# A change to a kernel

A Trainium2 kernel in raw Bass. Each change is traced through the code before it is run; then its result is given, and at the end why.

## The inputs

From the reference program:

~~~python
D_MODEL = 1024
BATCH = 1
SEQ = 256
DEPTH = 1
CHUNK = 64
MEM_LEN = 256
FOX_HEADS = 8
FOX_HEAD_DIM = 64
FOX_WIDTH = FOX_HEADS * FOX_HEAD_DIM
POOL_WIDTH = D_MODEL - FOX_WIDTH
POOL_WINDOWS = (2, 4, 8, 16)
POOL_GROUPS = len(POOL_WINDOWS)
POOL_GROUP_DIM = POOL_WIDTH // POOL_GROUPS
IN_COLS = 3 * FOX_WIDTH + POOL_WIDTH + FOX_HEADS
MEM_HEADS = 4
MEM_HEAD_DIM = 128
MEM_WIDTH = MEM_HEADS * MEM_HEAD_DIM
D_FF = ((-(-8 * D_MODEL // 3) + 255) // 256) * 256
Q_BLOCK = 128
EPS = 1e-6
DEPTH_2 = 2
N_A_LAYERS = DEPTH_2 // 2
N_B_LAYERS = DEPTH_2 - N_A_LAYERS
HEAD_DIM = 64
N_HEADS = D_MODEL // (2 * HEAD_DIM)
D_FF_2 = 2816
CONV_WIDTH = 3
NORM_EPS = 1e-6
_drawn_inputs = setup_inputs
def setup_inputs(seed=0):
    out = dict(first_inputs(seed))
    for name, value in second_inputs(seed + 1).items():
        if name != "x":
            out[name + "_2"] = value
    return out
def setup_inputs(seed=0):
    import zlib
    import numpy as np
    out = dict(_drawn_inputs(seed))
    spreads = {}
    factors = {'g_q_fox': 3.135,
     'g_k_fox': 3.151,
     'g_mem_q': 6.713,
     'g_mem_kv': 4.337,
     'g_q_mem': 6.553,
     'g_k_mem': 6.325,
     'g_ffn': 5.26,
     'kv_norm_g_2': 28.392,
     'attn_subln_g_2': 39.512,
     'norm_g_2': 6.601,
     'attn_lambda_2': 8.0}
    for name, (base, spread) in spreads.items():
        noise = np.random.default_rng([zlib.crc32(name.encode()), seed]).standard_normal(out[name].shape)
        drawn = base * np.exp(spread * noise) if base else spread * noise
        out[name] = __import__('jax').numpy.asarray(drawn.astype(out[name].dtype))
    for name, factor in factors.items():
        out[name] = (out[name] * factor).astype(out[name].dtype)
    return out
~~~

## The kernel

This version passes the check below. Parts that the changes do not touch are left out, as marked.

~~~python
import math
from contextlib import ExitStack
import numpy as np
import concourse.bass as bass
from concourse import mybir
F32 = mybir.dt.float32
F32R = mybir.dt.float32r
ALU = mybir.AluOpType
ACT = mybir.ActivationFunctionType
AX = mybir.AxisListType
P = 128
S = 256
# ... lines 13 to 15 left out
HALF = 512
# ... lines 17 to 21 left out
WINDOWS = (2, 4, 8, 16)
# ... lines 23 to 44 left out
ST = {n: i for i, n in enumerate(["h0", "mem", "h1", "h2", "h3", "y0", "h4", "y1", "h5", "y2", "h6", "y3",
                                  "h7", "y4", "h8", "y5"])}
MEAN = {n: 4.0 if n in ("y0", "y2", "y3", "y5") else 1.0 for n in ST}
H_UP = {n: i for i, n in enumerate(["mq", "ffn0", "ffn1", "cin", "ffn2", "ffn3", "q", "ffn4", "out"])}
# ... lines 49 to 57 left out
def build(nc, a, out):
# ... lines 59 to 62 left out
    with ctx:
        def sb(name, shape, dt=F32):
            return ctx.enter_context(nc.sbuf_tensor(name, shape, dt))
        def sem(name):
            return ctx.enter_context(nc.semaphore(name))
# ... lines 68 to 74 left out
        Z = sb("Z", [P, TOKS, 4 * HALF])
# ... lines 76 to 103 left out
        cnt16 = sb("cnt16", [P, 4, 16])
        wpool = sb("wpool", [P, 4, P])
        wf = sb("wf", [P, KD, FOX_H])
        wfhi = sb("wf_hi", [P, KD, FOX_H], F32R)
        wflo = sb("wf_lo", [P, KD, FOX_H], F32R)
        bf = sb("b_forget", [P, FOX_H])
        lamp = sb("lamp", [P, 4, DIFF_DH])
        lam4 = sb("lam4", [P, 4])
        SS = sb("row_squares", [P, len(ST), TOKS, 2])
        SV = sb("row_var", [P, len(ST), TOKS])
        RS = sb("row_rstd", [P, len(ST), TOKS])
        HS = sb("head_squares", [P, 5, 16])
        HV = sb("head_var", [P, 5, 16])
        HR = sb("head_rstd", [P, 5, 16])
        mhalf = sb("minus_half", [P, 16])
        fl = sb("forget", [P, 4, 16])
        cn = sb("cum_nat", [P, TOKS, FOX_H])
        fT = sb("forget_T", [FOX_H, S])
        logf = sb("log_f", [P, TOKS, CK])
        cT = sb("cum_T", [CK, S], F32R)
        nmax = sb("neg_max", [P, 32])
        lsum = sb("exp_sum", [P, 32])
        epsl = sb("eps_sum2", [P, 16])
        linv = sb("exp_inv", [P, 32])
        scores = [work[:, 384 * i:384 * i + 384] for i in range(4)]
        probs = [work[:, 1536 + 384 * i:1920 + 384 * i] for i in range(4)]
        pT = [work[:, 3072 + 512 * i:3584 + 512 * i] for i in range(2)]
        gate = work[:, 0:512].rearrange("p (t c) -> p t c", t=2)
        actn = work[:, 512:1024].rearrange("p (t c) -> p t c", t=2)
        uT = work[:, 1024:1024 + 4 * (S + 2)].rearrange("p (k t) -> p k t", k=4)
        convx = QT
        qz_g = [QT[:, :, :].rearrange("p (c m) t -> p m c t", m=2),
                Z[:, :, 0:D].rearrange("p m (c t) -> p m c t", c=4)]
        mprobs = [work[:, 512 * i:512 * i + 512] for i in range(4)]
        PAD = 8
        pool_rows = Z[:, :, 0:2 * (PAD + S)].rearrange("p t (g c) -> p t g c", g=2)
# ... lines 140 to 145 stand in the diff
        conv_places = [Z[:, :, 0:512], Z[:, :, 512:1024], Z[:, :, 1024:1536], Z[:, :, 1536:2048],
                       nat[:, :, 0:512], nat[:, :, 512:1024]]
        k_nat = [Z[:, :, 0:512], Z[:, :, 512:1024]]
        q_nat = [Z[:, :, 1024:1536], Z[:, :, 1536:2048]]
        B = [ctx.enter_context(nc.psum_tensor(f"B{i}", [P, HALF], F32)) for i in range(6)]
        T = [ctx.enter_context(nc.psum_tensor(f"T{i}", [P, HALF], F32)) for i in range(2)]
        PAIR = [(B[0], B[1]), (B[2], B[3]), (B[4], B[5])]
        TURN = [T[0], T[1], B[4], B[5]]
        TURN_LATE = [T[0], T[1], B[2], B[3]]
        def turn_banks(name):
            return TURN_LATE if name == "ffn4" else TURN
        GU = PAIR[2]
        FILL = PAIR[1]
        OUTP = (PAIR[1], PAIR[0])
        AO = (PAIR[0], PAIR[2])
        w_loaded = [sem(f"w_loaded{s}") for s in range(RING)]
        w_hi, w_lo, w_used = sem("w_hi_written"), sem("w_lo_written"), sem("w_unit_used")
        in_mem = [sem(f"mem_tok{t}_in") for t in range(TOKS)]
        in_x = [sem(f"x_tok{t}_in") for t in range(TOKS)]
        in_id, in_small, in_const = sem("ident_in"), sem("small_in"), sem("const_in")
        in_gain, in_xgain = sem("gain_rows_in"), sem("mix_gain_row_in")
        gain_T, gain_ok = sem("gains_turned"), sem("gains_ready")
        post_in = sem("post_gain_in")
        mem_t, mem_hi, mem_lo = sem("mem_chunks_turned"), sem("mem_T_hi_written"), sem("mem_T_lo_written")
        mix_t, mix_hi, mix_lo = sem("fox_out_turned"), sem("fox_T_hi_written"), sem("fox_T_lo_written")
        pool_hi, pool_lo = sem("pool_T_hi_written"), sem("pool_T_lo_written")
        fill_tok0 = sem("fill_group_tok0_done")
        t_done, xt_hi, xt_lo = sem("chunk_turned"), sem("xt_hi_written"), sem("xt_lo_written")
        ssq, rstd = sem("row_squares_summed"), sem("row_rstd_ready")
        h_up = sem("h_part_updated")
        tok0_done = sem("sum_tok0_half_done")
        mq_tok0 = sem("memory_queries_tok0_done")
        ev_a, ev_d = sem("group_evacuated_tok0"), sem("group_evacuated_tok1")
        hn_sq, hn_sum, hn_r, hn_x = sem("head_squared"), sem("head_summed"), sem("head_rstd"), sem("head_normed")
        ht, ht_a, ht_d = sem("heads_turned"), sem("heads_T_bank0_out"), sem("heads_T_bank1_out")
        wf_hi_s, wf_lo_s = sem("wf_hi_written"), sem("wf_lo_written")
        f_done, f_raw, f_out = sem("f_product"), sem("f_product_out"), sem("f_logit_out")
        f_act, f_log = sem("f_exp_ln"), sem("f_log_ready")
        c_done, c_out, c_hi = sem("cumsum_done"), sem("cumsum_out"), sem("cumsum_hi_written")
# ... lines 185 to 190 stand in the diff
        at_o, at_a = sem("attention_out"), sem("diff_probs_ready")
        pads_ok = sem("pool_pads_zero")
        alibi_ok = sem("alibi_ready")
        eps_l = sem("eps_sum2_ready")
        kv_t, kv_hi, kv_lo = sem("kv_chunks_turned"), sem("kv_T_hi_written"), sem("kv_T_lo_written")
        q_t, q_hi, q_lo = sem("q_chunks_turned"), sem("q_T_hi_written"), sem("q_T_lo_written")
        ao_t, ao_hi, ao_lo = sem("head_pair_turned"), sem("head_pair_T_hi_written"), sem("head_pair_T_lo_written")
        qz_ok = sem("query_halves_zeroed")
        lam_ok = sem("lambda_ready")
        gate_ok, act_ok, act_t, act_hi, act_lo = (sem("gate_ready"), sem("act_ready"), sem("act_turned"),
                                                  sem("act_hi_written"), sem("act_lo_written"))
        conv_p, conv_t, conv_u, conv_c, conv_x = (sem("conv_product_ready"), sem("conv_turned"), sem("conv_u_out"),
                                                  sem("conv_taps_summed"), sem("conv_x_ready"))
        dve_step, pool_step = sem("dve_step"), sem("pool_step")
        out_done = sem("out_written")
        block = ctx.enter_context(nc.Block())
        M_S, M_X, M_E, M_R = FOX_H, 2 * FOX_H, 2 * FOX_H, FOX_H
        D_S, D_X, D_E, D_R = M_S + MEM_H, M_X + MEM_H, M_E + 2 * MEM_H, M_R + MEM_H
        HT_QF, HT_KF, HT_KM, HT_QM, HT_KD, HT_QD = 0, 1, 2, 3, 4, 6
        FEED_U, FEED_B = (1, 2, 5, 6), (3, 4, 7, 8)
        EV_IN, EV_MEMKV, EV_CIN, EV_K, EV_Q0, EV_V0, EV_Q1, EV_V1 = 0, 4, 6, 12, 14, 15, 16, 17
        EV_P = EV_IN + 3
        SLOTS = ((2, 3), (3, 2), (3, 3), (3, 2), (3, 2), (3, 3), (3, 2), (3, 2))
        HN_D = 5
        FILL_Q, FILL_V = ((3, 3), (3, 4)), ((2, 3), (3, 3), (2, 2), (1, 0))
        @block.sync
        def _(sp):
            def load(u, slot, parts):
                if not (isinstance(u, int) and u < RING):
                    sp.wait_ge(w_lo, u - RING + 1)
                for dst, src in parts:
                    sp.dma_start(dst, src).then_inc(w_loaded[slot], 16)
            def k_unit(u, w, k0, col):
                v = w.rearrange("(k p) f -> p k f", p=P)
                r = raw[u % RING][:, :].rearrange("p (k c) -> p k c", k=4)
# ... lines 226 to 245 left out
            def k_groups(u0, w, cols):
                for g, col in enumerate(cols):
# ... lines 248 to 251 left out
            for n, (k0, col) in enumerate(((4, 0), (4, 512), (0, 0), (0, 512))):
# ... lines 253 to 267 left out
            for n, (k0, col) in enumerate(((0, 0), (0, 512), (4, 0), (4, 512))):
# ... lines 269 to 277 left out
        def _(pool):
            steps = [0]
            def link(ins):
                steps[0] += 1
                ins.then_inc(pool_step, 1)
                pool.wait_ge(pool_step, steps[0])
            for o, n in ((G_MEMKV, "g_mem_kv"), (G_MEMQ, "g_mem_q"), (G_FFN, "g_ffn")):
                pool.dma_start(grow2[o - G_ROWS1:o - G_ROWS1 + 8, :],
                               a[n][0].rearrange("(k c) -> k c", c=P)).then_inc(in_gain, 16)
            pool.dma_start(grow2[32:40, :], a["kv_norm_g_2"].rearrange("(k c) -> k c", c=P)).then_inc(in_gain, 16)
            pool.dma_start(grow2[40:44, :], a["pool_scale"][0].rearrange("(k c) -> k c", c=P)).then_inc(in_gain, 16)
            pool.dma_start(grow2[44:45, :], a["attn_subln_g_2"]).then_inc(in_gain, 16)
            for r, n in ((45, "g_q_fox"), (46, "g_k_fox")):
                for c in range(2):
                    pool.dma_start(grow2[r:r + 1, 64 * c:64 * c + 64], a[n]).then_inc(in_gain, 16)
            pool.dma_start(grow2[47:48, :], a["g_q_mem"]).then_inc(in_gain, 16)
            pool.dma_start(grow2[48:49, :], a["g_k_mem"]).then_inc(in_gain, 16)
            pool.dma_start(grow1[0:96, :], a["norm_g_2"].rearrange("l i (k c) -> (l i k) c", c=P)).then_inc(in_gain, 16)
            pool.dma_start(grow1[96:120, :], a["conv_k_2"].rearrange("l w (k c) -> (l w k) c", c=P))\
                .then_inc(in_gain, 16)
            pool.memset(logf[:, :, :], 0.0).then_inc(logf_0, 1)
            pool.memset(mhalf[:, :], -0.5).then_inc(pool_step, 1)
            steps[0] += 1
            pool.wait_ge(pool_step, steps[0])
            with nc.allow_non_contiguous_dma(reason="8 columns of w_in"):
                pool.dma_start(wf[:, :, :], a["w_in"][0].rearrange("(k p) f -> p k f", p=P)[:, :, 2048:2056])\
                    .then_inc(in_small, 16)
            pool.dma_start(bf[:, :], a["b_forget"][0].partition_broadcast(P)).then_inc(in_small, 16)
            pool.dma_start(wpool[:, :, :], a["w_pool"][0].rearrange("g c d -> c g d")).then_inc(in_small, 16)
            pool.dma_start(lamp[:, :, :], a["attn_lambda_2"][0].partition_broadcast(P)).then_inc(in_small, 16)
            for dst, name in ((tri, "c_tri"), (foxmask, "c_mask"), (dist, "c_dist"), (sel, "c_sel"), (cnt16, "c_cnt")):
                full = (slice(None),) * len(dst.shape)
                pool.dma_start(dst[full], a[name][full]).then_inc(in_const, 16)
            def post_gain(b, layer, i):
                pool.wait_ge(*((h_up, 4 * (3 + b - 1) + 4) if b else (py_done, 1)))
                pool.dma_start(gpost[:, :], a["norm_g_2"][layer, i].partition_broadcast(P)).then_inc(post_in, 16)
# ... lines 314 to 320 stand in the diff
                        dst = win[level % 2]
                        link(pool.tensor_tensor(dst[:, PAD:PAD + S], src[:, PAD:PAD + S], src[:, PAD - d:PAD + S - d],
                                                ALU.add))
                        src = dst
                    link(pool.tensor_scalar(wmean, src[:, PAD:PAD + S], 1.0 / w, 0.0, ALU.mult, ALU.add))
                    link(pool.tensor_tensor(wmean[:, 0:16], src[:, PAD:PAD + 16], cnt16[:, g, :], ALU.mult))
                    pool.tensor_tensor(mixT[:, g, :], wmean, poolT[g][:, PAD:PAD + S], ALU.subtract)\
                        .then_inc(mixed_ok, 1)
                    pool.wait_ge(mixed_ok, g + 1)
            def rsqrt(dst, var, src, scale, eps, done):
                link(pool.tensor_scalar(var, src, scale, eps, ALU.mult, ALU.add))
                pool.tensor_tensor(dst, var, mhalf[:, 0:dst.shape[1]], ALU.pow).then_inc(done, 1)
            def row_stat(name):
                s = ST[name]
                for t in range(TOKS):
                    pool.wait_ge(ssq, 4 * s + 2 * t + 2)
                    v = SV[:, s, t:t + 1]
                    link(pool.tensor_scalar(v, SS[:, s, t, 0:1], SS[:, s, t, 1:2], MEAN[name] * EPS, ALU.add, ALU.add))
                    pool.tensor_tensor(RS[:, s, t:t + 1], v, mhalf[:, 0:1], ALU.pow).then_inc(rstd, 1)
            def head_stat(n, count, dh, m=1.0):
                pool.wait_ge(hn_sum, n + 1)
                rsqrt(HR[:, n, 0:count], HV[:, n, 0:count], HS[:, n, 0:count], m / dh, m * EPS, hn_r)
            row_stat("h0")
            pool.wait_ge(in_const, 80)
            for g in range(2):
                pool.tensor_copy(selr[g], sel[:, 4 * g:4 * g + 4, :]).then_inc(sel_ok, 1)
            head_stat(0, TOKS * FOX_H, FOX_DH)
            head_stat(1, TOKS * FOX_H, FOX_DH)
            row_stat("mem")
            pool.wait_ge(ht, 2 * HT_KF + 2)
            pool.memset(pool_rows[:, :, :, 0:PAD], 0.0).then_inc(pads_ok, 1)
            windows()
            head_stat(2, TOKS * MEM_H, MEM_DH)
            row_stat("h1")
            for t in range(TOKS):
                c = slice(t * MEM_H, t * MEM_H + MEM_H)
                pool.wait_ge(hn_sum, 3 + t + 1)
                link(pool.tensor_scalar(HV[:, 3, c], HS[:, 3, c], 1.0 / MEM_DH, EPS, ALU.mult, ALU.add))
                link(pool.tensor_tensor(HV[:, 3, c], HV[:, 3, c], mhalf[:, 0:MEM_H], ALU.pow))
                pool.tensor_tensor(HR[:, 3, c], HV[:, 3, c], RS[:, ST["h1"], t:t + 1].to_broadcast([P, MEM_H]),
                                   ALU.mult).then_inc(hn_r, 1)
# ... lines 362 to 367 left out
            for n, g in enumerate((2, 4)):
                pool.wait_ge(ev_a, EV_CIN + g + 1)
                pool.wait_ge(ev_d, EV_CIN + g + 1)
                pool.tensor_tensor(conv_places[g - 1], conv_places[g - 1], conv_places[g], ALU.mult).then_inc(conv_p, 1)
# ... lines 372 to 385 left out
            for i in range(DIFF_H):
                pool.tensor_scalar(slopeI[i // 4][:, i % 4, :], ident[:, :], slopes[i], 0.0, ALU.mult, ALU.add)\
# ... lines 388 to 397 left out
            for p in range(4):
# ... lines 399 to 402 left out
                link(pool.tensor_tensor(e, l0, l0, ALU.mult))
                pool.tensor_scalar(epsl[:, c], epsl[:, c], SUB_M * EPS, 0.0, ALU.mult, ALU.add).then_inc(eps_l, 1)
# ... lines 405 to 411 left out
        def _(act):
# ... lines 413 to 432 left out
            def tok_squares(stat, src, t, waits):
                for half in range(2):
# ... lines 435 to 438 left out
                    act.activation(junk[:, :], src(t, half), ACT.Square, scale=math.sqrt(MEAN[stat] / D),
# ... lines 440 to 456 left out
            def evac(e, u_last, dst, pair, stat):
                act.wait_ge(w_used, u_last + 1)
                act.wait_ge(rstd, 2 * ST[stat] + 1)
                act.activation(dst, pair[0][:, :], ACT.Copy, scale=RS[:, ST[stat], 0:1]).then_inc(ev_a, 1)
            def head_square(n, src, e):
# ... lines 462 to 465 left out
                act.activation(SQ[:, :].rearrange("p (t c) -> p t c", t=2), src, ACT.Square).then_inc(hn_sq, 1)
            def heads_out(n, dst, gain_col=None, scale=1.0, bank=T[0]):
                act.wait_ge(ht, 2 * n + 1)
                g = scale if gain_col is None else gains[:, gain_col:gain_col + 1]
                act.activation(dst, bank[:, :].rearrange("p (c t) -> p c t", c=2), ACT.Copy, scale=g)\
# ... lines 471 to 480 left out
            def fill_evac(g, dst, stat):
                act.wait_ge(fill_tok0, g + 1)
                act.wait_ge(rstd, 2 * ST[stat] + 1)
                act.activation(dst, FILL[0][:, :], ACT.Copy, scale=RS[:, ST[stat], 0:1]).then_inc(ev_a, 1)
# ... lines 485 to 492 left out
            def probs_out(r0, i, cols, bank=None):
# ... lines 494 to 496 left out
                src = T[i % 2] if bank is None else bank
                act.activation(pT[i % 2][:, 0:cols], src[:, 0:cols], ACT.Copy).then_inc(at_c, 1)
            def causal_exp(x0, i, src):
                act.wait_ge(at_x, x0 + 2 * i + 2)
                for t, c0, c1 in ((0, 0, 128), (1, 128, 384)):
                    col = 2 * i + t
                    act.activation(probs[i % 4][:, c0:c1], src[:, c0:c1], ACT.Exp,
# ... lines 504 to 521 left out
            evac(EV_IN, 1, Z[:, 0, 0:512], PAIR[0], "h0")
            act.wait_ge(sel_ok, 2)
            head_square(0, Z[:, :, 0:512], EV_IN)
# ... lines 525 to 533 left out
            evac(EV_IN + 1, 3, Z[:, 0, 512:1024], PAIR[1], "h0")
            act.wait_ge(gain_ok, 6)
            fox_queries_out()
            head_square(1, Z[:, :, 512:1024], EV_IN + 1)
# ... lines 538 to 542 left out
            evac(EV_IN + 2, 5, Z[:, 0, 1536:2048], PAIR[2], "h0")
# ... lines 544 to 546 left out
            for i in range(FOX_H):
# ... lines 548 to 553 left out
                elif i == 1:
                    mem_round_hi(3)
                    fill_evac(0, Z[:, 0, 1024:1536], "h0")
                    split_at(9)
                elif i == 2:
# ... lines 559 to 561 left out
                    act.activation(pool_rows[:, 0, :, PAD:PAD + S], T[1][:, :].rearrange("p (c t) -> p c t", c=2), ACT.Copy)\
                        .then_inc(pt_out, 1)
# ... lines 564 to 668 left out
            def conv_u_out(p):
# ... lines 670 to 672 left out
                else:
                    act.wait_ge(pads_ok, 4)
# ... lines 675 to 792 left out
        def _(dve):
            steps = [0]
            def link(ins):
                steps[0] += 1
                ins.then_inc(dve_step, 1)
                dve.wait_ge(dve_step, steps[0])
            def split(u, slot):
                dve.wait_ge(w_hi, u + 1)
                dve.tensor_tensor(wlo[slot][:, :], raw[slot][:, :], whi[slot][:, :].bitcast(F32), ALU.subtract)\
# ... lines 802 to 806 left out
            def turned_lo(name, gain_cols, t, k0=0, k1=KD):
                for k in range(k0, min(k1, CHUNKS[name])):
# ... lines 809 to 812 left out
                    dve.scalar_tensor_tensor(out=xlo[:, k, x], in0=turn_banks(name)[k // 2][:, (k % 2) * P:(k % 2) * P + P],
                                             scalar=gains[:, g:g + 1], in1=xhi[:, k, x].bitcast(F32),
                                             op0=ALU.mult, op1=ALU.subtract).then_inc(xt_lo, 1)
# ... lines 816 to 826 left out
            def evac(e, u_last, dst, pair, stat):
                dve.wait_ge(w_used, u_last + 1)
                dve.wait_ge(rstd, 2 * ST[stat] + 2)
                dve.tensor_scalar(dst, pair[1][:, :], RS[:, ST[stat], 1:2], None, ALU.mult).then_inc(ev_d, 1)
            def head_sum(n, heads, dh):
                dve.wait_ge(hn_sq, n + 1)
                dve.tensor_reduce(HS[:, n, 0:TOKS * heads], SQ[:, :].rearrange("p (h d) -> p h d", d=dh), AX.X, ALU.add)\
                    .then_inc(hn_sum, 1)
            def head_scale(n, x, heads, dh):
                dve.wait_ge(hn_r, n + 1)
                v = x.rearrange("p t (h d) -> p t h d", d=dh)
                for t in range(TOKS):
                    r = HR[:, n, t * heads:(t + 1) * heads].unsqueeze(2).to_broadcast([P, heads, dh])
                    dve.tensor_tensor(v[:, t], v[:, t], r, ALU.mult).then_inc(hn_x, 1)
            def heads_out(n, dst, gain_col=None, scale=1.0, bank=T[1]):
                dve.wait_ge(ht, 2 * n + 2)
                g = scale if gain_col is None else gains[:, gain_col:gain_col + 1]
                dve.tensor_scalar(dst, bank[:, :].rearrange("p (c t) -> p c t", c=2), g, None, ALU.mult)\
                    .then_inc(ht_d, 1)
            def h_update(reader, u_last, t, pairs=PAIR):
                for half in range(2):
                    dve.wait_ge(*((w_used, u_last + 1) if t else (tok0_done, 2 * H_UP[reader] + half + 1)))
                    part = h[:, t, half * HALF:half * HALF + HALF]
                    dve.tensor_tensor(part, part, pairs[half][t][:, :], ALU.add).then_inc(h_up, 1)
            def post_update(b, stat, reader, t, pairs=PAIR):
                if t == 0:
                    dve.wait_ge(post_in, 16 * (b + 1))
                else:
                    dve.wait_ge(h_up, h_ready(reader, 0, 1))
                for half in range(2):
                    c = slice(half * HALF, half * HALF + HALF)
                    dve.wait_ge(ssq, 4 * ST[stat] + 2 * t + half + 1)
                    ins = dve.tensor_tensor(tmp[:, half, :], pairs[half][t][:, :], gpost[:, c], ALU.mult)
                link(ins)
                dve.wait_ge(rstd, 2 * ST[stat] + t + 1)
                for half in range(2):
                    c = slice(half * HALF, half * HALF + HALF)
                    dve.scalar_tensor_tensor(out=h[:, t, c], in0=tmp[:, half, :], scalar=RS[:, ST[stat], t:t + 1],
                                             in1=h[:, t, c], op0=ALU.mult, op1=ALU.add).then_inc(h_up, 1)
            dve.memset(win[0], 0.0).then_inc(pads_ok, 1)
            dve.memset(win[1], 0.0).then_inc(pads_ok, 1)
            dve.memset(gains[:, G_ONE:G_ONE + 1], 1.0).then_inc(gain_ok, 1)
            dve.memset(qz_g[0][FOX_DH:P, 0], 0.0).then_inc(qz_ok, 1)
            dve.memset(qz_g[0][0:FOX_DH, 1], 0.0).then_inc(qz_ok, 1)
            dve.wait_ge(gain_T, 1)
            dve.tensor_copy(gains[:, G_MIX:G_MIX + 8], T[0][:, 0:8]).then_inc(gain_ok, 1)
            dve.wait_ge(gain_ok, 2)
            def mem_round_lo(r):
                t, k0 = r // 2, 4 * (r % 2)
                dve.wait_ge(mem_hi, 4 * r + 4)
                for j in range(4):
                    g, x = G_MEMKV + k0 + j, slice(t * P, t * P + P)
                    dve.scalar_tensor_tensor(out=ylo[:, k0 + j, x], in0=T[1][:, j * P:j * P + P],
                                             scalar=gains[:, g:g + 1], in1=yhi[:, k0 + j, x].bitcast(F32),
                                             op0=ALU.mult, op1=ALU.subtract).then_inc(mem_lo, 1)
            def fill_evac(unit, dst, stat):
# ... lines 883 to 888 stand in the diff
                    dve.tensor_reduce(nmax[:, col:col + 1], src[:, c0:c1], AX.X, ALU.max, negate=True)\
                        .then_inc(at_x, 1)
            def fox_max(i):
                dve.wait_ge(at_s, i + 1)
                if i >= 4:
                    dve.wait_ge(at_e, 2 * (i - 3))
                for t, c0, c1 in ((0, 0, 128), (1, 128, 384)):
                    dve.scalar_tensor_tensor(out=scores[i % 4][:, c0:c1], in0=B[i % 2][:, c0:c1],
                                             scalar=cn[:, t, i:i + 1], in1=foxmask[:, c0:c1], op0=ALU.add,
                                             op1=ALU.add).then_inc(at_m, 1)
                dve.wait_ge(at_m, 2 * i + 2)
                row_max(i, scores[i % 4])
            split_at(0)
            turned("x", lambda k: G_MIX + k, U_IN, late_split="between")
            dve.wait_ge(gain_T, 2)
            dve.tensor_copy(gains[:, 0:G_ROWS1], T[0][:, 0:G_ROWS1]).then_inc(gain_ok, 1)
            dve.tensor_copy(gains[:, G_ROWS1 + 8:G_ROWS1 + G_ROWS2], T[0][:, 136:128 + G_ROWS2]).then_inc(gain_ok, 1)
            dve.wait_ge(gain_ok, 4)
            for g, dh in ((G_QF, FOX_DH), (G_QM, MEM_DH)):
                dve.tensor_scalar(gains[:, g:g + 1], gains[:, g:g + 1], dh ** -0.5, None, ALU.mult).then_inc(gain_ok, 1)
            dve.wait_ge(gain_ok, 6)
            dve.wait_ge(wf_hi_s, 1)
            dve.tensor_tensor(wflo[:, :, :], wf[:, :, :], wfhi[:, :, :].bitcast(F32), ALU.subtract).then_inc(wf_lo_s, 1)
            split_at(3)
            evac(EV_IN, 1, Z[:, 1, 0:512], PAIR[0], "h0")
            head_sum(0, FOX_H, FOX_DH)
            for i in range(2):
                link(dve.tensor_tensor(work[:, 64 * i:64 * i + DIFF_DH], lamp[:, 2 * i, :], lamp[:, 2 * i + 1, :], ALU.mult))
                dve.reduce_sum(lam4[:, i:i + 1], work[:, 64 * i:64 * i + DIFF_DH], AX.X).then_inc(lam_ok, 1)
            split_at(4)
            head_scale(0, Z[:, :, 0:512], FOX_H, FOX_DH)
            dve.wait_ge(f_done, 2)
            f2 = fl[:, 0, :].rearrange("p (t c) -> p t c", t=2)
            for t in range(TOKS):
                dve.scalar_tensor_tensor(out=f2[:, t, :], in0=T[1][:, 8 * t:8 * t + 8], scalar=RS[:, ST["h0"], t:t + 1],
                                         in1=bf[:, :], op0=ALU.mult, op1=ALU.add).then_inc(f_out, 1)
            dve.wait_ge(f_out, 2)
            dve.scalar_tensor_tensor(out=fl[:, 1, :], in0=fl[:, 0, :], scalar=-1.0, in1=fl[:, 0, :], op0=ALU.mult,
# ... lines 927 to 929 left out
            dve.scalar_tensor_tensor(out=lam4[:, 0:1], in0=lam4[:, 3:4], scalar=-lambda_init, in1=lam4[:, 2:3],
                                     op0=ALU.add, op1=ALU.subtract).then_inc(lam_ok, 1)
            dve.wait_ge(f_act, 2)
            dve.wait_ge(logf_0, 1)
            for c in (0, 64):
                dve.scalar_tensor_tensor(out=logf[:, :, c:c + FOX_H], in0=f2, scalar=0.0,
                                         in1=fl[:, 3, :].rearrange("p (t c) -> p t c", t=2), op0=ALU.min,
                                         op1=ALU.subtract).then_inc(f_log, 1)
            evac(EV_IN + 1, 3, Z[:, 1, 512:1024], PAIR[1], "h0")
            dve.wait_ge(ht, 2 * HT_QF + 2)
            for m in range(2):
                r = slice(m * FOX_DH, m * FOX_DH + FOX_DH)
                ins = dve.tensor_scalar(qz_g[0][r, m, 2:4, :], T[1][r, :].rearrange("p (c t) -> p c t", c=2),
                                        gains[r, G_QF:G_QF + 1], None, ALU.mult)
            ins.then_inc(ht_d, 1)
            head_sum(1, FOX_H, FOX_DH)
            split_at(6)
            head_scale(1, Z[:, :, 512:1024], FOX_H, FOX_DH)
            mem_round_lo(0)
            split_at(7)
            dve.wait_ge(c_done, 1)
            dve.tensor_copy(cn[:, :, :], B[2][:, 0:16].rearrange("p (t c) -> p t c", t=2)).then_inc(c_out, 1)
            dve.wait_ge(c_hi, 1)
            low = slice(64, CK)
            dve.tensor_tensor(cT[low, :], B[3][low, 0:S], cT[low, :].bitcast(F32), ALU.subtract).then_inc(c_out, 1)
            evac(EV_IN + 2, 5, Z[:, 1, 1536:2048], PAIR[2], "h0")
            heads_out(HT_KF, KT[:, 2:4, :], G_KF)
            split_at(8)
            dve.wait_ge(in_const, 80)
            dve.wait_ge(c_out, 2)
            fox_max(0)
            fox_max(1)
            for i in range(FOX_H):
                if i == 0:
                    mem_round_lo(1)
                elif i == 1:
                    mem_round_lo(3)
                if i + 2 < FOX_H:
                    fox_max(i + 2)
                if i == 0:
                    mem_round_lo(2)
                elif i == 1:
                    fill_evac(U_IN + 7, Z[:, 1, 1024:1536], "h0")
                    split_at(9)
                elif i == 2:
                    split_at(10)
                elif i == 3:
                    split_at(11)
# ... lines 978 to 984 stand in the diff
                    head_sum(2, MEM_H, MEM_DH)
                elif i == 6:
                    split_at(13)
                    dve.wait_ge(pool_hi, 4)
                    for g in range(4):
                        dve.scalar_tensor_tensor(out=xlo[:, 4 + g, :], in0=B[g // 2][:, g % 2 * S:g % 2 * S + S],
                                                 scalar=gains[:, G_POOL + g:G_POOL + g + 1],
                                                 in1=xhi[:, 4 + g, :].bitcast(F32), op0=ALU.mult, op1=ALU.subtract)\
                            .then_inc(pool_lo, 1)
            fill_evac(U_MEMKV + 3, memV[:, 1, :], "mem")
            def values_out(e0, count, v0, heads, dh):
                dve.wait_ge(at_e, e0 + count)
                link(dve.reciprocal(linv[:, 0:count], lsum[:, 0:count]))
                dve.wait_ge(at_v, v0 + heads)
                r = linv[:, 0:count].rearrange("p (h t) -> p t h", t=2)
                for t in range(TOKS):
                    dve.tensor_tensor(nat[:, t, 0:HALF].rearrange("p (h d) -> p h d", d=dh),
                                      B[4 + t][:, :].rearrange("p (h d) -> p h d", d=dh),
                                      r[:, t].unsqueeze(2).to_broadcast([P, heads, dh]), ALU.mult).then_inc(at_o, 1)
            values_out(0, 16, 0, FOX_H, FOX_DH)
            head_scale(2, nat[:, :, HALF:D], MEM_H, MEM_DH)
            split_at(14)
            for t in range(TOKS):
                dve.wait_ge(mix_hi, t + 1)
                dve.tensor_tensor(xlo[:, 0:4, t * P:t * P + P], T[t][:, :].rearrange("p (k c) -> p k c", k=4),
                                  xhi[:, 0:4, t * P:t * P + P].bitcast(F32), ALU.subtract).then_inc(mix_lo, 1)
            heads_out(HT_KM, memKT[:, 2:4, :], G_KM, bank=B[5])
            split_at(15, 16)
            for t in range(TOKS):
                h_update("mq", U_OUT + 3, t, OUTP)
                turned_lo("mq", lambda k: G_MEMQ + k, t, 0, 4)
                if t == 0:
                    split_at(17)
                turned_lo("mq", lambda k: G_MEMQ + k, t, 4)
            for t in range(TOKS):
                c = slice(t * MEM_H, t * MEM_H + MEM_H)
                dve.wait_ge(hn_sq, 3 + t + 1)
                dve.tensor_reduce(HS[:, 3, c], SQ[:, t * HALF:t * HALF + HALF].rearrange("p (h d) -> p h d", d=MEM_DH),
                                  AX.X, ALU.add).then_inc(hn_sum, 1)
                dve.wait_ge(hn_r, 3 + t + 1)
                dve.tensor_tensor(Z[:, t, 0:HALF].rearrange("p (h d) -> p h d", d=MEM_DH),
                                  PAIR[0][t][:, :].rearrange("p (h d) -> p h d", d=MEM_DH),
                                  HR[:, 3, c].unsqueeze(2).to_broadcast([P, MEM_H, MEM_DH]), ALU.mult).then_inc(hn_x, 1)
            dve.wait_ge(ht, 2 * HT_QM + 2)
            dve.tensor_scalar(QT[:, 0:4, P:2 * P], T[1][:, :].rearrange("p (c t) -> p c t", c=4), gains[:, G_QM:G_QM + 1],
                              None, ALU.mult).then_inc(ht_d, 1)
# ... lines 1031 to 1039 left out
            def kv_round_lo(r):
                t, k0 = r // 2, 4 * (r % 2)
                dve.wait_ge(kv_hi, r + 1)
                for j in range(4):
                    g, x = G_KV + k0 + j, slice(t * P, t * P + P)
                    ins = dve.scalar_tensor_tensor(out=ylo[:, k0 + j, x], in0=T[1][:, j * P:j * P + P],
                                                   scalar=gains[:, g:g + 1], in1=yhi[:, k0 + j, x].bitcast(F32),
                                                   op0=ALU.mult, op1=ALU.subtract)
                ins.then_inc(kv_lo, 1)
            def ffn(f, stat, reader, gain, update=lambda t: None, late_split=None, kv=False):
# ... lines 1050 to 1052 left out
                def act_of(j, pair):
                    for t in range(TOKS):
                        dve.wait_ge(gate_ok, 2 * (FJ * f + j) + t + 1)
                        dve.scalar_tensor_tensor(out=actn[:, t, :], in0=pair[t][:, 256:512],
                                                 scalar=RS[:, ST[stat], t:t + 1], in1=gate[:, t, :],
                                                 op0=ALU.mult, op1=ALU.mult).then_inc(act_ok, 1)
                def act_out(j, hi=ahi[:, :], lo=alo[:, :]):
                    dve.wait_ge(act_hi, FJ * f + j + 1)
                    dve.tensor_tensor(lo, T[0][:, :], hi.bitcast(F32), ALU.subtract).then_inc(act_lo, 1)
# ... lines 1062 to 1092 left out
            def conv_taps(p):
                dve.wait_ge(conv_u, p + 1)
                for w in (1, 0):
                    for k in (2 * p, 2 * p + 1):
# ... lines 1097 to 1099 left out
                        ins = dve.scalar_tensor_tensor(out=convx[:, k, :], in0=uT[:, k % 4, w:w + S], scalar=g,
                                                       in1=convx[:, k, :], op0=ALU.mult, op1=ALU.add)
# ... lines 1102 to 1105 left out
            def conv_gate(p):
# ... lines 1107 to 1109 left out
                dve.tensor_tensor(x, T[p % 2][:, :].rearrange("p (k t) -> p k t", k=2), x, ALU.mult).then_inc(conv_x, 1)
            def conv_lo(p):
                k = slice(2 * p, 2 * p + 2)
                dve.wait_ge(xt_hi, XT["cout"] + 2 * p + 2)
                dve.tensor_tensor(xlo[:, k, :], convx[:, k, :], xhi[:, k, :].bitcast(F32), ALU.subtract)\
# ... lines 1115 to 1117 left out
            for g in (1, 2, 3):
                split_at(U_CIN + 2 * g + 2, U_CIN + 2 * g + 3)
                if g == 1:
                    dve.memset(uT[:, :, 0:2], 0.0).then_inc(pads_ok, 1)
# ... lines 1122 to 1143 left out
            def q_round_lo(j):
                dve.wait_ge(q_hi, j + 1)
                for c in range(2):
                    g = n2(1, 2) + 2 * j + c
                    ins = dve.scalar_tensor_tensor(out=xlo[:, 2 * j + c, :], in0=T[j % 2][:, c * S:c * S + S],
                                                   scalar=gains[:, g:g + 1], in1=xhi[:, 2 * j + c, :].bitcast(F32),
                                                   op0=ALU.mult, op1=ALU.subtract)
                ins.then_inc(q_lo, 1)
            def queries_out(g, bank):
                dve.wait_ge(ht, 2 * (HT_QD + g) + 2)
                dve.wait_ge(qz_ok, 2 * g + 4)
                for m in range(2):
                    r = slice(m * DIFF_DH, m * DIFF_DH + DIFF_DH)
                    ins = dve.tensor_scalar(qz_g[g][r, m, 2:4, :], bank[r, :].rearrange("p (c t) -> p c t", c=2),
                                            DIFF_DH ** -0.5, None, ALU.mult)
# ... lines 1159 to 1179 left out
            def combine(i):
# ... lines 1181 to 1183 left out
                link(dve.reciprocal(linv[:, l1], lsum[:, l1]))
                link(dve.scalar_tensor_tensor(out=linv[:, l0], in0=lsum[:, l0], scalar=lam4[:, 0:1], in1=linv[:, l1],
                                              op0=ALU.mult, op1=ALU.mult))
                for t, c0, c1 in ((0, 0, 128), (1, 128, 384)):
                    dve.scalar_tensor_tensor(out=p0[:, c0:c1], in0=p1[:, c0:c1],
                                             scalar=linv[:, 4 * i + t:4 * i + t + 1], in1=p0[:, c0:c1],
                                             op0=ALU.mult, op1=ALU.add).then_inc(at_a, 1)
            def o_sum(p):
                c = slice(4 * p, 4 * p + 4)
                dve.wait_ge(hn_sq, HN_D + p + 1)
                link(dve.tensor_reduce(HS[:, 4, c], osq[:, p % 2, :].rearrange("p (h d) -> p h d", d=2 * DIFF_DH), AX.X,
                                       ALU.add))
                dve.wait_ge(eps_l, p + 1)
                dve.scalar_tensor_tensor(out=HV[:, 4, c], in0=HS[:, 4, c], scalar=SUB_M / (2 * DIFF_DH),
                                         in1=epsl[:, c], op0=ALU.mult, op1=ALU.add).then_inc(hn_sum, 1)
            def o_norm(p):
                dve.wait_ge(hn_r, HN_D + p + 1)
                r = HR[:, 4, 4 * p:4 * p + 4].rearrange("p (t h) -> p t h", t=TOKS).unsqueeze(3)
                dve.tensor_tensor(nat[:, :, p * S:p * S + S].rearrange("p t (h d) -> p t h d", d=P),
                                  B[p][:, :].rearrange("p (t h d) -> p t h d", t=TOKS, d=P),
                                  r.to_broadcast([P, TOKS, 2, P]), ALU.mult).then_inc(at_o, 1)
            def heads_lo(p):
                dve.wait_ge(ao_hi, p + 1)
                x = slice(2 * p, 2 * p + 2)
                dve.scalar_tensor_tensor(out=xlo[:, x, :], in0=T[1][:, :].rearrange("p (c t) -> p c t", c=2),
                                         scalar=gains[:, G_SUB:G_SUB + 1], in1=xhi[:, x, :].bitcast(F32),
                                         op0=ALU.mult, op1=ALU.subtract).then_inc(ao_lo, 1)
# ... lines 1211 to 1255 left out
        def _(pe):
            def turn(name, t, j, src, waits):
# ... lines 1258 to 1261 left out
                for k in (2 * j, 2 * j + 1):
                    ins = pe.transpose(turn_banks(name)[j][:, (k % 2) * P:(k % 2) * P + P], src[:, t, k * P:k * P + P], ident[:, :])
# ... lines 1264 to 1280 left out
            def first_group(u, name, banks, src, waits, halves=False, tok0=None, turned=False, turn_at=(5, 7)):
                for j in range(0 if turned else 2 if halves else 4):
                    turn(name, 0, j, src, waits)
                for t in range(TOKS):
                    for k in range(KD):
# ... lines 1286 to 1293 left out
                        if halves and t == 0 and k == 3:
                            turn(name, 0, 2, src, waits)
                            turn(name, 0, 3, src, waits)
                        if t == 0 and k in turn_at:
                            turn(name, 1, 2 * turn_at.index(k), src, waits)
                            turn(name, 1, 2 * turn_at.index(k) + 1, src, waits)
# ... lines 1300 to 1314 left out
            def heads_turn(n, src, banks=T):
                for b in range(2):
                    for c in range(2):
                        for t in range(TOKS):
                            col = (2 * b + c) * P
                            ins = pe.transpose(banks[b][:, (2 * c + t) * P:(2 * c + t) * P + P],
                                               src[:, t, col:col + P], ident[:, :])
# ... lines 1322 to 1354 left out
            def causal_turn(i, src, done, bank=None):
                for b in range(3):
                    ins = pe.transpose((T[i % 2] if bank is None else bank)[:, b * P:b * P + P], src[:, b * P:b * P + P],
# ... lines 1358 to 1372 left out
            def fox_values(i):
                pe.wait_ge(at_c, i + 1)
                d = slice(64 * i, 64 * i + 64)
                causal_values(i, B[4][:, d], B[5][:, d], Z[:, :, 1536 + 64 * i:1600 + 64 * i])
            def pool_turn(b):
                for c in range(2):
                    for t in range(TOKS):
                        col = 1024 + (2 * b + c) * P
                        ins = pe.transpose(T[1][:, (2 * c + t) * P:(2 * c + t) * P + P], Z[:, t, col:col + P], ident[:, :])
# ... lines 1382 to 1404 left out
                    pe.wait_ge(f_raw, 1)
                    for t in range(TOKS):
                        ins = pe.transpose(T[1][:, 8 * t:8 * t + 8], fT[:, t * P:t * P + P], ident[0:FOX_H, 0:FOX_H])
                    ins.then_inc(f_done, 1)
                for t in range(TOKS):
                    ins = product(PAIR[1][t], (U_IN + 3) % RING, columns(k), k, t, False, k == KD - 1)
            ins.then_inc(w_used, 1)
            pe.wait_ge(f_out, 2)
            pe.wait_ge(hn_x, 2)
            heads_turn(HT_QF, Z[:, :, 0:512])
            k_unit(U_IN + 4, PAIR[2], 0)
            t_free_heads(HT_QF)
            mem_round(0)
            pe.wait_ge(f_log, 2)
            pe.wait_ge(in_const, 80)
            evacuated(EV_IN + 1)
            for t in range(TOKS):
                for j in range(t + 1):
                    pe.matmul(B[2][:, 8 * t:8 * t + 8], tri[:, j, t * P:t * P + P], logf[:, j, 0:FOX_H],
                              start=j == 0, stop=j == t)
            for j in range(TOKS):
                ins = pe.matmul(B[3][0:CK, 0:S], logf[:, j, :], tri[:, j, :], start=j == 0, stop=j == 1)
            ins.then_inc(c_done, 1)
            k_unit(U_IN + 5, PAIR[2], 4)
            pe.wait_ge(hn_x, 4)
            pe.wait_ge(mem_lo, 4)
            heads_turn(HT_KF, Z[:, :, 512:1024])
            fill(0, 3)
            pe.wait_ge(c_out, 2)
            pe.wait_ge(sel_ok, 2)
            evacuated(EV_IN)
            t_free_heads(HT_KF)
            fox_scores(0)
            fill(3, 5)
            fox_scores(1)
            fill(5, 6)
# ... lines 1441 to 1447 stand in the diff
                        ins = pe.matmul(B[g // 2][:, g % 2 * S:g % 2 * S + S], wpool[:, g, :], mixT[:, g, :], start=True,
                                        stop=True)
                    ins.then_inc(py_done, 1)
                n0, n1 = SLOTS[i]
                fill(done, done + n0)
                pe.wait_ge(at_e, 2 * i + 2)
                if i:
                    pe.wait_ge(at_c, i)
                causal_turn(i, probs[i % 4], at_r, T[0])
                if i == 0 or i == 1:
                    mem_round(2 * i + 1)
                if i == 2:
                    pe.wait_ge(mem_lo, 16)
                    evacuated(EV_P)
                    pool_turn(0)
                if i == 3:
                    pe.wait_ge(pt_out, 1)
                    pool_turn(1)
                if i + 2 < FOX_H:
                    fox_scores(i + 2)
                fill(done + n0, done + n0 + n1)
                done += n0 + n1
                if i == 0:
                    evacuated(EV_IN + 2)
                fox_values(i)
                if i == 0:
                    mem_round(2)
            def out_part(u, banks, t, k0):
                for k in range(k0, k0 + 4):
                    ins = product(banks[t], u % RING, columns(k), k, t, k == 4, k == 3)
                return ins
            pe.wait_ge(w_lo, U_OUT + 1)
            pe.wait_ge(pool_lo, 4)
            evacuated(EV_MEMKV + 1)
            out_part(U_OUT, OUTP[0], 0, 4)
            out_part(U_OUT, OUTP[0], 1, 4).then_inc(w_used, 1)
# ... lines 1484 to 1505 left out
            def turn_queries(t):
                for c in range(MEM_H):
                    ins = pe.transpose(T[t][:, c * P:c * P + P], Z[:, t, c * P:c * P + P], ident[:, :])
# ... lines 1509 to 1637 left out
            def conv_feed(p, is_b):
                if not is_b:
                    pe.wait_ge(conv_p, p // 2 + 1)
                    src = Z[:, :, 512:1024] if p < 2 else Z[:, :, 1536:2048]
                    if p >= 2:
                        pe.wait_ge(conv_x, p - 1)
                else:
                    evacuated(EV_CIN + (0 if p < 2 else 5))
                    src = Z[:, :, 0:512] if p < 2 else nat[:, :, 512:1024]
                    pe.wait_ge(conv_u, p + 1)
                for k in range(2):
                    c = (2 * p + k) % 4 * P
                    for t in range(TOKS):
                        ins = pe.transpose(T[p % 2][:, (2 * k + t) * P:(2 * k + t) * P + P], src[:, t, c:c + P],
# ... lines 1652 to 1857 left out
def constants():
# ... lines 1859 to 1867 left out
    cnt = np.stack([1.0 / np.minimum(np.arange(16) + 1, w) for w in WINDOWS]).astype(np.float32)
# ... lines 1869 to 1889 left out
~~~

## The check

Each version is built for the chip and then run in the instruction-level simulator with its race detector on. The run must end, and the outputs must be finite and agree with the reference within bounds. A version can fail by a data race, a semaphore race, a deadlock, NaN or inf, wrong values, a read of memory that it has not written, or a refusal by the build. The simulator fills memory that was never written with NaN and refuses most reads of bytes that still belong to an earlier tile.

## Change 1, to the kernel above

~~~diff
--- before.py
+++ after.py
@@ -140,6 +140,7 @@
         poolT = [pool_rows[:, g // 2, g % 2, :] for g in range(4)]
         kt_hi = KT[:, 4:8, :].rearrange("p c t -> p (c t)")
         win = [kt_hi[:, (PAD + S) * i:(PAD + S) * (i + 1)] for i in range(2)]
+        win16 = [Z[:, i, 2 * (PAD + S):3 * (PAD + S)] for i in range(2)]
         wmean = kt_hi[:, 2 * (PAD + S):2 * (PAD + S) + S]
         mixT = gpost[:, :].rearrange("p (g t) -> p g t", g=4)
         osq = Z[:, :, 2 * HALF:3 * HALF]
@@ -185,6 +186,7 @@
         logf_0, sel_ok = sem("log_f_zeroed"), sem("selectors_ready")
         pt_done, pt_out = sem("pool_turned"), sem("pool_T_out")
         mixed_ok, py_done = sem("pool_mixed"), sem("pool_product")
+        mixed16_ok, pads16_ok = sem("widest_window_mixed"), sem("widest_window_pads_zero")
         at_s, at_m, at_x, at_e, at_r, at_c, at_v = (sem("scores_done"), sem("scores_masked"), sem("row_max_ready"),
                                                     sem("exp_done"), sem("probs_turned"), sem("probs_T_out"),
                                                     sem("values_done"))
@@ -314,7 +316,7 @@
             def windows():
                 pool.wait_ge(pt_out, 2)
                 pool.wait_ge(pads_ok, 3)
-                for g, w in enumerate(WINDOWS):
+                for g, w in enumerate(WINDOWS[:3]):
                     src = poolT[g]
                     for level in range(g + 1):
                         d = 1 << level
@@ -883,6 +885,18 @@
                 dve.wait_ge(w_used, unit + 1)
                 dve.wait_ge(rstd, 2 * ST[stat] + 2)
                 dve.tensor_scalar(dst, FILL[1][:, :], RS[:, ST[stat], 1:2], None, ALU.mult).then_inc(ev_d, 1)
+            def widest_window():
+                src = poolT[3]
+                for level in range(4):
+                    d = 1 << level
+                    dst = win16[level % 2]
+                    link(dve.tensor_tensor(dst[:, PAD:PAD + S], src[:, PAD:PAD + S], src[:, PAD - d:PAD + S - d], ALU.add))
+                    src = dst
+                dve.scalar_tensor_tensor(out=mixT[:, 3, 16:S], in0=src[:, PAD + 16:PAD + S], scalar=1.0 / WINDOWS[3],
+                                         in1=poolT[3][:, PAD + 16:PAD + S], op0=ALU.mult, op1=ALU.subtract)
+                link(dve.tensor_tensor(src[:, PAD:PAD + 16], src[:, PAD:PAD + 16], cnt16[:, 3, :], ALU.mult))
+                dve.tensor_tensor(mixT[:, 3, 0:16], src[:, PAD:PAD + 16], poolT[3][:, PAD:PAD + 16], ALU.subtract)\
+                    .then_inc(mixed16_ok, 1)
             def row_max(i, src):
                 for t, c0, c1 in ((0, 0, 128), (1, 128, 384)):
                     col = 2 * i + t
@@ -978,7 +992,12 @@
                     dve.wait_ge(pt_done, 2)
                     dve.tensor_copy(pool_rows[:, 1, :, PAD:PAD + S], T[1][:, :].rearrange("p (c t) -> p c t", c=2))\
                         .then_inc(pt_out, 1)
+                    for w in win16:
+                        dve.memset(w[:, 0:PAD], 0.0).then_inc(pads16_ok, 1)
                 elif i == 4:
+                    dve.wait_ge(pt_out, 2)
+                    dve.wait_ge(pads16_ok, 2)
+                    widest_window()
                     fill_evac(U_MEMKV + 1, nat[:, 1, HALF:D], "mem")
                 elif i == 5:
                     split_at(12)
@@ -1441,7 +1460,8 @@
             done = 6
             for i in range(FOX_H):
                 if i == 7:
-                    pe.wait_ge(mixed_ok, 4)
+                    pe.wait_ge(mixed_ok, 3)
+                    pe.wait_ge(mixed16_ok, 1)
                     pe.wait_ge(in_small, 64)
                     pe.wait_ge(at_m, 16)
                     for g in range(4):
~~~

### Trace

1. The diff hunk by hunk.
- `win16`: two views of `Z[:, i, 528:792]` (PAD+S = 264), one in each token plane, 264 columns each.
- Two semaphores: `mixed16_ok` and `pads16_ok`.
- Pool `windows()` loops over `WINDOWS[:3]`, so g = 0..2 only; `mixed_ok` now ends at 3.
- DVE `widest_window()`: reads `poolT[3]` and `cnt16[:, 3, :]`, writes `win16` and `mixT[:, 3, :]`.
- DVE, head 3: memsets columns 0:8 of both `win16` views, each incrementing `pads16_ok`.
- DVE, head 4: waits `pt_out` 2 and `pads16_ok` 2, then runs `widest_window()` ahead of the `nat` evacuation.
- PE, head 7: waits `mixed_ok` 3 and `mixed16_ok` 1.

2. `win16` placement. `pool_rows = Z[:, :, 0:2 * (PAD + S)]` covers columns 0:528, so 528:792 starts exactly behind it. Z is 2048 wide per token. The columns formerly held normalized K, `Z[:, :, 512:1024]`. Is K still being read at the memsets? Its reader is `heads_turn(HT_KF, Z[:, :, 512:1024])` on PE, issued before the head loop. The memsets come after DVE's `dve.wait_ge(pt_done, 2)`, and `pool_turn(1)` sits at i == 3, later on PE. The Trainium skill's TensorE page says matmuls start and complete in program order, and a transpose is a matmul, so the K reads are over. The ACT square that read K precedes `head_sum(1, ...)` on DVE through `hn_sq`. The V and pool columns, 1024 and up, are disjoint. Closed against the printed users.

3. The arithmetic of the tree. Level 0 (d = 1): poolT[3] to win16[0]. Level 1 (d = 2): win16[0] to win16[1]. Level 2 (d = 4): win16[1] to win16[0]. Level 3 (d = 8): win16[0] to win16[1]. Each output covers 8:264, and the reads reach 7, 6, 4 and 0 respectively. Levels 1 to 3 read pads of `win16`, which `dve.wait_ge(pads16_ok, 2)` covers, since both increments come from the two memsets. Each level is linked through `dve_step`, so the in-engine read after write is waited for.

4. The mean. Columns 16:256 of the mix use src/16 minus the row. Columns 0:16 use `src * cnt16[:, 3, :]`, and `cnt = 1.0 / np.minimum(np.arange(16) + 1, w)` gives 1/(i+1). Does the old code scale the first 16 columns twice? Its line multiplies `src[:, PAD:PAD + 16]`, not `wmean`, so no. The in-place product touches src 8:24, while the preceding `scalar_tensor_tensor` reads src 24:264: disjoint. The values agree.

5. `cnt16` on DVE. It is DMA-loaded with `in_const` 16, the last of five, total 80. DVE has `dve.wait_ge(in_const, 80)` before `fox_max(0)`, well ahead of head 4. Closed.

6. The pad of `poolT[3]`. `poolT[3] = pool_rows[:, 1, 1, :]`, that is Z[:, 1, 264:528]. Its interior 8:264 is written by DVE itself in `dve.tensor_copy(pool_rows[:, 1, :, PAD:PAD + S], ...)`, covered by `pt_out` 2. Its columns 0:8 are written by Pool:
`pool.memset(pool_rows[:, :, :, 0:PAD], 0.0).then_inc(pads_ok, 1)`.
Level 0 reads `src[:, PAD - d:PAD + S - d]` with d = 1, columns 7:263. Column 7, Z[:, 1, 271], is a byte that Pool zeroes. What orders this read after the memset?
- The old reader was Pool, with `pool.wait_ge(pads_ok, 3)`: two DVE memsets of `win` plus this one.
- The new reader waits on `pt_out` and `pads16_ok`. `pads16_ok` is raised only by DVE. `pt_out` is raised by ACT for plane 0 and by DVE for plane 1. Neither is raised by Pool.

7. Could an indirect path order them? Pool's order is `row_stat("h0")`, `sel_ok`, `head_stat(0)`, `head_stat(1)`, `row_stat("mem")`, wait `ht`, memset, `windows()`, `head_stat(2)`.
- Pool signals before the memset (among them `rstd` for h0 and mem, `hn_r` 1 and 2, `sel_ok`) say nothing of the memset.
- Pool signals after it are `pads_ok`, `pool_step`, `mixed_ok`, then `hn_r` 3. `pool_step` is waited on only by Pool's own `link` in the printed lines. `mixed_ok` is waited on by Pool and by PE at i == 7, later than DVE's head 4. `hn_r` 3 is used by `head_scale(2, ...)`, after the head loop.
- ACT's printed `pads_ok` wait is `act.wait_ge(pads_ok, 4)` in `conv_u_out`, much later. The lines before ACT's plane-0 copy are partly left out, but that copy writes 8:264 and 272:528, which the pads do not touch, and the old design needs no such wait there.
- The memset's own gate is `ht` 2*HT_KF+2, which PE raises. It makes the memset start after K is turned; it does not make DVE wait.

So no happens-before edge is printed from the memset to DVE's level 0 read.

8. What the read would meet. If in time Pool is normally past the memset long before head 4, the value would probably be zero. If late, column 271 would hold an old normalized Q value. The engines are independent and synchronize only through semaphores, as the Trainium skill's architecture page states, so likely timing is not an order. A happens-before race detector has a cross-engine write/read pair on the same SBUF bytes with nothing between.

9. Concurrent use with Pool `windows()`. Pool uses poolT[0..2], `win` and `wmean` in KT, and mixT[0..2]; DVE uses poolT[3], Z 528:792 and mixT[3]. Disjoint. Shared reads of `cnt16` are at different groups and both are reads. `gpost` is reloaded only after `py_done`. Closed.

10. Liveness and counts. DVE's head 4 needs `pt_out` 2, from ACT at head 2 and DVE at head 3, neither depending on the window result. PE at head 7 needs `mixed_ok` 3 (Pool gives 3) and `mixed16_ok` 1. Pool's in-loop `mixed_ok` wait of g+1 reaches 3. `head_stat(2)` follows, behind its wait for `hn_sum` 3, which DVE raises at head 5. No cycle. The unsignalled 16:S write of mixT[3] precedes the linked product and the signalling subtract on the same FIFO engine. All DVE operands start at partition 0 in SBUF, at most two tensor inputs each: legal.

11. Weighing. Placement, values, counts and legality close. The one open item is the Pool memset of `poolT[3]`'s pad against DVE's level 0 read, unordered on every schedule because `pads_ok` 3 stayed with Pool's `windows()` and did not come along with the fourth window. The forecast is a data race reported at the first `tensor_tensor` of `widest_window`. The remaining doubt is an ordering inside a left-out line.

Verdict before the run: it fails with a data race (chance of passing: 6 in 100).

### Result

The version failed with a data race.

~~~text
RaceCondition: Single-core race (core 0)
READ(Z) without proper synchronization with prior op WRITE(Z) which is Pool instruction #45, but this READ is only synchronized with Pool instructions through #40.
Prior Instruction I-632 :  PL Memset wait:S[heads_turned]>=4 out=[dt.float32@Z_set:[[4096, 128], [2048, 2], [264, 2], [1, 8]]] mode=Const constant=0  update:S[pool_pads_zero]++1
Current Instruction I-2350 : DVE TensorTensor wait:S[widest_window_pads_zero]>=2 out=[dt.float32@Z_set+536:[[4096, 128], [1, 256]]] in=[dt.float32@Z_set+2320:[[4096, 128], [1, 256]], dt.float32@Z_set+2319:[[4096, 128], [1, 256]]] op=AluOpType.add  update:S[dve_step]++1
~~~

## Trying a fix

Step 6 found it: Z offset 2319 is plane 1 column 271, pool_rows' last pad column, zeroed by I-632 (Pool #45). I-2350 is ordered only through Pool #40. DVE needs the pads_ok count of 3 that windows() waits for; one wait in front of widest_window() supplies it.

~~~diff
--- before.py
+++ after.py
@@ -997,4 +997,5 @@
                 elif i == 4:
                     dve.wait_ge(pt_out, 2)
+                    dve.wait_ge(pads_ok, 3)
                     dve.wait_ge(pads16_ok, 2)
                     widest_window()
~~~

The first three pads_ok increments are two DVE memsets of win and the Pool memset, so a count of 3 includes the latter. The printed fourth increment follows this wait on DVE and cannot race with it. Pool's memset needs only ht 4 after row_stat("mem"), whose rstd the next fill_evac already needs, so no new cycle appears. A hidden second fault in the reuse of Z columns 528:792, or a left-out waiter on mixed_ok 4, remains the risk, and it looks small. Chance of passing: 90 in 100.

The patched version passed the check.

The run confirms that with DVE's wait for `pads_ok` 3 the check passes; the patched version was not run on a chip. The wait cures the fault and keeps the fourth window on DVE. It gives up only DVE's freedom to start that window before Pool's pad memset. That the first three increments are those named holds for the printed lines.

## Why change 1 failed

The deciding rule is in the Trainium skill's architecture page: engines synchronize only through semaphores, and unsynced access to the same memory is a real hazard. Before the change Pool both zeroed this pad and read it, behind its own `pool.wait_ge(pads_ok, 3)`.

On a chip. There is no order here either: a late memset would put an old value into the sums. How likely that is was not run.

The trace in hindsight. Steps 6 and 7 decided it, and they hold on the missing edge.

Step 7 is false where it says "`pool_step` is waited on only by Pool's own `link` in the printed lines": Pool also waits on it directly after the `mhalf` memset. Pool is still the one engine printed as waiting on it, so the finding stands.

Step 7's doubt about left-out lines is settled by "only synchronized with Pool instructions through #40". Step 8's supposition that Pool is "normally past the memset long before head 4" is a guess, not run. Steps 2 and 7 rested partly on left-out lines. The pass of the patched version supports the closures on placement, values and counts in the simulator.

To carry over. When part of a computation moves to another engine, list every producer of the bytes it reads, padding columns included, and check that the new engine's read is ordered after each producer's write, for instance by a wait on the semaphore that the write raises or by a chain of waits that starts at it.
